# A change to a kernel

A Trainium2 kernel in Tile. Each change is traced through the code before it is run; then its result is given, and at the end why.

## The inputs

From the reference program:

~~~python
D_MODEL = 1024
BATCH = 1
SEQ = 256
DEPTH = 2
N_HEADS = 16
HEAD_DIM = D_MODEL // N_HEADS
ROPE_DIM = HEAD_DIM // 4
ROPE_THETA = 500000.0
ATTN_SCALE = HEAD_DIM ** -0.5
DILATED_PAIRS = ((128, 1), (512, 4), (2048, 16))
N_DIL = len(DILATED_PAIRS)
BAND_BLOCK = 128
MOBA_BLOCK = 256
MOBA_TOPK = 3
MOBA_QCHUNK = 128
D_FF = 2816
CONV_WIDTH = 3
RMS_EPS = 1e-6
N_LAYERS_A = (DEPTH + 1) // 2
N_LAYERS_B = DEPTH // 2
kernel_name = "hybrid_dilated_moba_convffn"
_drawn_inputs = setup_inputs
def setup_inputs(seed: int = 0) -> dict:
    key = jax.random.key(seed)
    ks = jax.random.split(key, 16)
    hd_all = N_HEADS * HEAD_DIM
    def w(k, shape, fan_in):
        return jax.random.normal(k, shape, jnp.float32) * fan_in ** -0.5
    def gain(k, shape):
        return 1.0 + 0.1 * jax.random.normal(k, shape, jnp.float32)
    return {
        'x': jax.random.normal(ks[0], (BATCH, SEQ, D_MODEL), jnp.float32),
        'attn_norm': gain(ks[1], (DEPTH, D_MODEL)),
        'a_w_qkv': w(ks[2], (N_LAYERS_A, D_MODEL, 3 * N_DIL * hd_all), D_MODEL),
        'a_q_norm': gain(ks[3], (N_LAYERS_A, N_DIL, HEAD_DIM)),
        'a_k_norm': gain(ks[4], (N_LAYERS_A, N_DIL, HEAD_DIM)),
        'a_w_o': w(ks[5], (N_LAYERS_A, hd_all, D_MODEL), hd_all),
        'b_w_qkv': w(ks[6], (N_LAYERS_B, D_MODEL, 3 * hd_all), D_MODEL),
        'b_q_norm': gain(ks[7], (N_LAYERS_B, HEAD_DIM)),
        'b_k_norm': gain(ks[8], (N_LAYERS_B, HEAD_DIM)),
        'b_w_o': w(ks[9], (N_LAYERS_B, hd_all, D_MODEL), hd_all),
        'ffn_norm': gain(ks[10], (DEPTH, D_MODEL)),
        'ffn_w_up': w(ks[11], (DEPTH, D_MODEL, 2 * D_FF), D_MODEL),
        'ffn_conv_w': w(ks[12], (DEPTH, CONV_WIDTH, 2 * D_FF), CONV_WIDTH),
        'ffn_conv_b': 0.01 * jax.random.normal(ks[13], (DEPTH, 2 * D_FF), jnp.float32),
        'ffn_w_down': w(ks[14], (DEPTH, D_FF, D_MODEL), D_FF),
    }
def setup_inputs(seed=0):
    import zlib
    import numpy as np
    out = dict(_drawn_inputs(seed))
    spreads = {}
    factors = {'a_q_norm': 2.836,
     'a_k_norm': 2.823,
     'b_q_norm': 3.488,
     'b_k_norm': 3.897,
     'ffn_conv_b': 5.261}
    for name, (base, spread) in spreads.items():
        noise = np.random.default_rng([zlib.crc32(name.encode()), seed]).standard_normal(out[name].shape)
        drawn = base * np.exp(spread * noise) if base else spread * noise
        out[name] = __import__('jax').numpy.asarray(drawn.astype(out[name].dtype))
    for name, factor in factors.items():
        out[name] = (out[name] * factor).astype(out[name].dtype)
    return out
~~~

## The kernel

This version passes the check below.

~~~python
from contextlib import ExitStack
import numpy as np
import concourse.bass as bass
import concourse.tile as tile
from concourse import mybir
from concourse.masks import make_identity
from concourse._compat import with_exitstack
F32 = mybir.dt.float32
F32R = mybir.dt.float32r
I32 = mybir.dt.int32
AF = mybir.ActivationFunctionType
ALU = mybir.AluOpType
AX = mybir.AxisListType
P = 128
D = 1024
S = 256
NH = 16
HD = 64
NG = 3
DFF = 2816
NFB = DFF // P
PK = 8 + 128 + 128 + 2 * 8 * NFB
EPS = 1e-6
HS = 4
SW = HS * HD
NSEC = NH // HS
NEG = -1.0e30
PAIRS = ((128, 1), (512, 4), (2048, 16))
RAW, WB, QB, TB, AHEAD = 4, 8, 5, 6, 5
FINE, WARM = 4, 9
PUMPS = (0, 0, 1, 2, 1, 1, 1, 0, 2, 1, 1)
OUT_UNITS = ((0, 0), (0, 1), (1, 0), (1, 1), (0, 2), (1, 2), (0, 3), (1, 3))
OUT_ORDER = (((1, 0, 0, 1), (1, 1, 0, 1), (2, 0, 2, 3), (0, 1, 2), (1, 0, 4, 5), (0, 0, 6), (0, 0, 7), (0, 1, 3), (1, 1, 4),
              (1, 1, 5), (0, 1, 6), (0, 1, 7)),
             tuple((1, 0, u) for u in range(8)) + tuple((int(u < 6), 1, u) for u in range(8)))
def r32(ap):
    return ap.bitcast(F32)
class Stream:
    def __init__(self, nc, pool, srcs):
        self.nc, self.pool, self.srcs = nc, pool, srcs
        self.raw, self.parts = [], []
        self.taken = self.free = self.done = 0
        self.gone = set()
    def load(self, n=RAW):
        while len(self.raw) < min(len(self.srcs), self.done + n):
            src = self.srcs[len(self.raw)]
            t = self.pool.tile(list(src.shape), F32, name="raw", bufs=RAW)
            if len(src.shape) > 3 and src.shape[2] > 1:
                for i in range(src.shape[1]):
                    self.nc.sync.dma_start(t[:, i], src[:, i])
            else:
                self.nc.sync.dma_start(t, src)
            self.raw.append(t)
    @staticmethod
    def pieces(i):
        return (slice(0, 1), slice(1, 2)) if i < FINE else (slice(None),)
    def start(self, n=1):
        for _ in range(n):
            if len(self.parts) < min(len(self.srcs), self.free + WB):
                raw = self.raw[len(self.parts)]
                hi = self.pool.tile(list(raw.shape), F32R, name="whi", bufs=WB)
                lo = self.pool.tile(list(raw.shape), F32R, name="wlo", bufs=WB)
                for i in self.pieces(len(self.parts)):
                    self.nc.scalar.activation(hi[:, i], raw[:, i], AF.Copy)
                self.parts.append((hi, lo))
    def finish(self, n=WB):
        while self.done < len(self.parts) and n > 0:
            n -= 1
            hi, lo = self.parts[self.done]
            for i in self.pieces(self.done):
                self.nc.vector.tensor_sub(lo[:, i], self.raw[self.done][:, i], r32(hi[:, i]))
            self.done += 1
            self.load()
    def pump(self, n=1):
        self.start(n)
        self.finish()
    def take(self, n):
        while len(self.parts) < self.taken + n:
            k = len(self.parts)
            self.pump()
            assert len(self.parts) > k
        self.taken += n
        return [(i, *self.parts[i]) for i in range(self.taken - n, self.taken)]
    def release(self, *units):
        self.gone.update(u[0] for u in units)
        while self.free in self.gone:
            self.free += 1
@with_exitstack
def trunk_kernel(ctx, tc, x, a_w_qkv, a_w_o, b_w_qkv, b_w_o, ffn_norm, ffn_w_up, ffn_w_down, gains, pack, mask_a, mask_b,
                 x_t, out):
    nc = tc.nc
    cp = ctx.enter_context(tc.tile_pool(name="cp", bufs=1))
    wp = ctx.enter_context(tc.tile_pool(name="wp", bufs=1))
    bp = ctx.enter_context(tc.tile_pool(name="bp", bufs=1))
    sp = ctx.enter_context(tc.tile_pool(name="sp", bufs=1))
    ps = ctx.enter_context(tc.tile_pool(name="ps", bufs=1, space=bass.MemoryType.PSUM))
    ctx.enter_context(tc.manual_schedule())
    def qkv_cols(w, k0, nk, c0, n, stride):
        row = w.shape[1]
        return bass.AP(tensor=w.tensor, offset=w.offset + k0 * P * row + c0,
                       ap=[[row, P], [P * row, nk], [stride, n], [1, SW]])
    def qkv_units(w, ng):
        h3 = ng * NH * HD
        for sec in range(NSEC):
            for g in range(ng):
                c0 = g * NH * HD + sec * SW
                yield from (qkv_cols(w, 2 * u, 2, c0, 2, h3) for u in range(4))
            c0 = 2 * h3 + sec * SW
            if ng == 3:
                yield from (qkv_cols(w, 2 * u, 2, c0, 2, NH * HD) for u in range(4))
                c0 += 2 * NH * HD
            yield from (qkv_cols(w, 4 * u, 4, c0, 1, SW) for u in range(2))
    def out_units(w):
        wv = w.rearrange("(k p) n -> p k n", p=P)
        for n, u in OUT_UNITS:
            yield wv[:, 2 * u:2 * u + 2, n * 512:(n + 1) * 512]
    NPAIR = NFB // 2
    NT = 3
    DOWNS = {f: (2 * f - 4, 2 * f - 3) for f in range(2, NPAIR - NT + 2)}
    def ffn_units(l):
        wu = ffn_w_up[l].rearrange("(k p) n -> p k n", p=P)
        wd = ffn_w_down[l].rearrange("(b p) n -> p b n", p=P)
        for f in range(NPAIR):
            for j in range(2):
                c0 = j * DFF + f * 2 * P
                yield from (wu[:, 4 * h:4 * h + 4, c0:c0 + 2 * P] for h in range(2))
            yield from (wd[:, b, :] for b in DOWNS.get(f, ()))
        for b in range(NFB - 2 * NT, NFB):
            yield wd[:, b, :]
    ws = Stream(nc, wp, [u for l, (q, ng, o) in enumerate(((a_w_qkv[0], NG, a_w_o[0]), (b_w_qkv[0], 1, b_w_o[0])))
                         for it in (qkv_units(q, ng), out_units(o), ffn_units(l)) for u in it])
    now = [0]
    first, pre, mid, post = {}, {}, {}, {}
    def at(table, dt, fn, *args):
        table.setdefault(now[0] + dt, []).append((fn, args))
    def turn(fn, pump=2):
        t = now[0]
        ws.start(min(pump, 1 if len(ws.parts) - ws.taken >= AHEAD else 2))
        for f, a in first.pop(t, ()):
            f(*a)
        ws.finish(1)
        for f, a in pre.pop(t, ()):
            f(*a)
        ws.finish()
        if fn is not None:
            fn()
        for f, a in post.pop(t, ()):
            f(*a)
        now[0] += 1
    xr = cp.tile([P, 2, D], F32, name="xr")
    def gain_row(l):
        g = cp.tile([P, D], F32, name="gain", bufs=1)
        nc.gpsimd.dma_start(g, ffn_norm[l:l + 1, :].to_broadcast([P, D]))
        return g
    def load_T(c, h):
        nc.sync.dma_start(x_T[c][:, h * 512:(h + 1) * 512], x_t[:, c, h * 512:(h + 1) * 512])
    gn = cp.tile([P, 2, 8], F32, name="gn")
    nc.sync.dma_start(gn, gains.rearrange("p (l k) -> p l k", l=2))
    x_T = [xr[:, c, :] for c in range(2)]
    load_T(0, 0)
    ident = cp.tile([P, P], F32, name="ident")
    make_identity(nc, ident)
    ones = cp.tile([P, 1], F32, name="ones")
    nc.gpsimd.memset(ones, 1.0)
    mhalf = cp.tile([P, 2 * HS], F32, name="mhalf")
    nc.gpsimd.memset(mhalf, -0.5)
    ws.load(2)
    load_T(1, 0)
    load_T(0, 1)
    ws.load(3)
    load_T(1, 1)
    ws.load(4)
    pk = cp.tile([P, PK], F32, name="pk")
    nc.sync.dma_start(pk, pack)
    mA = cp.tile([P, 768], F32, name="mA")
    mB = cp.tile([P, 384], F32, name="mB")
    gcol = pk[:, 0:8].rearrange("p (j g) -> p j g", j=2)
    tabs = [pk[:, 8 + 64 * l:72 + 64 * l].rearrange("p (c j d) -> p c j d", c=2, j=2) for l in range(2)]
    gbf = pk[:, 136:264].rearrange("p (m d) -> p m d", d=16)
    cwT = [pk[:, 264 + l * 176:440 + l * 176] for l in range(2)]
    CG = cp.tile([P, 2, 4, 2, 16], F32, name="CG")
    SG = cp.tile([P, 2, 4, 2, 16], F32, name="SG")
    gqk = cp.tile([P, 4], F32, name="gqk")
    def gain_tables():
        for tab, m0, m1 in ((tabs[0], 0, 6), (tabs[1], 6, 8)):
            for c in range(2):
                n = m1 - m0
                g = gbf[:, m0:m1]
                o = CG[:, c].rearrange("p g j d -> p (g j) d")[:, m0:m1]
                nc.gpsimd.tensor_mul(o, tab[:, c, 0:1, :].to_broadcast([P, n, 16]), g)
                o = SG[:, c].rearrange("p g j d -> p (g j) d")[:, m0:m1]
                nc.gpsimd.tensor_mul(o[:, :, 0:8], tab[:, c, 1:2, 0:8].to_broadcast([P, n, 8]), g[:, :, 8:16])
                nc.gpsimd.tensor_mul(o[:, :, 8:16], tab[:, c, 1:2, 8:16].to_broadcast([P, n, 8]), g[:, :, 0:8])
        nc.gpsimd.tensor_mul(gqk, gcol[:, 0, :], gcol[:, 1, :])
        nc.gpsimd.tensor_scalar(gqk, gqk, HD ** -0.5, None, op0=ALU.mult)
        nc.gpsimd.memset(gqk[0:16, :], HD ** -0.5)
        nc.gpsimd.memset(gqk[64:80, :], HD ** -0.5)
    def rsqrt_pool(ssq, scale, eps, keep=None):
        n = ssq.shape[-1]
        v = sp.tile([P, 2 * HS], F32, name="rs_v", bufs=2)[:, 0:n]
        nc.gpsimd.tensor_scalar(v, ssq, scale, eps, op0=ALU.mult, op1=ALU.add)
        y = sp.tile([P, 2 * HS], F32, name="rs_y", bufs=4)[:, 0:n] if keep is None else keep
        nc.gpsimd.tensor_tensor(y, v, mhalf[:, 0:n], op=ALU.pow)
        return y
    class Norm:
        def __init__(self, dst, c):
            self.dst, self.c = dst, c
            self.acc = sp.tile([P, 2], F32, name="nacc", bufs=2)
        def square(self, h):
            junk = sp.tile([P, 512], F32, name="sq", bufs=2)
            nc.scalar.activation(junk, xr[:, self.c, h * 512:(h + 1) * 512], AF.Square,
                                 accum_out=self.acc[:, h:h + 1])
        def flip(self, src, name="acc", bufs=3):
            t = ps.tile([P, 512], F32, name=name, bufs=bufs)
            for k in range(4):
                nc.tensor.transpose(t[:, k * P:(k + 1) * P], src[:, k * P:(k + 1) * P], ident)
            return t
    class FullNorm(Norm):
        def __init__(self, dst, c, gain):
            super().__init__(dst, c)
            self.gain = gain
        def scale(self):
            ssq = sp.tile([P, 1], F32, name="rn_s", bufs=4)
            nc.gpsimd.tensor_add(ssq, self.acc[:, 0:1], self.acc[:, 1:2])
            r = rsqrt_pool(ssq, 1.0 / D, EPS, sp.tile([P, 1], F32, name="rn_r", bufs=4))
            self.xn = []
            for h in range(2):
                xn = bp.tile([P, 512], F32, name="qk", bufs=4)
                sl = slice(h * 512, (h + 1) * 512)
                nc.vector.scalar_tensor_tensor(xn, xr[:, self.c, sl], r, self.gain[:, sl], op0=ALU.mult, op1=ALU.mult)
                self.xn.append(xn)
        def transpose(self, h):
            split_T(self.dst, h * 4, 4, self.c, self.flip(self.xn[h]))
    class LateNorm(Norm):
        def __init__(self, dst, c, gain):
            super().__init__(dst, c)
            self.gain = gain
        def scale(self):
            self.ssq = sp.tile([P, 1], F32, name="rn_s", bufs=4)
            nc.gpsimd.tensor_add(self.ssq, self.acc[:, 0:1], self.acc[:, 1:2])
            self.offset()
            self.factor()
        def offset(self):
            self.eps = sp.tile([P, 1], F32, name="rn_e", bufs=4)
            nc.gpsimd.tensor_scalar(self.eps, self.ssq, EPS / D, EPS * EPS, op0=ALU.mult, op1=ALU.add)
        def factor(self):
            self.r = rsqrt_pool(self.ssq, 1.0 / D, EPS, sp.tile([P, 1], F32, name="rn_r", bufs=4))
        def transpose(self, h):
            xg = bp.tile([P, 512], F32, name="qk", bufs=4)
            t = self.flip(xr[:, self.c, h * 512:(h + 1) * 512], ("S", "PT")[self.c], 2)
            g = self.gain[:, h * 4:h * 4 + 4, None].to_broadcast([P, 4, P])
            nc.vector.tensor_mul(xg.rearrange("p (k t) -> p k t", t=P), t.rearrange("p (k t) -> p k t", t=P), g)
            split_T(self.dst, h * 4, 4, self.c, xg)
    class FirstNorm(LateNorm):
        def __init__(self, dst, c, gain, src, ssq):
            self.dst, self.c, self.gain = dst, c, gain
            self.src, self.ssq, self.sq = src, ssq, []
        def split(self, k0, nk):
            cs = slice(self.c * P, (self.c + 1) * P)
            ks = [(self.dst[:, k, 0, cs], self.dst[:, k, 1, cs], self.src[:, k * P:(k + 1) * P], self.gain[:, k:k + 1])
                  for k in range(k0, k0 + nk)]
            for hi, lo, src, g in ks:
                nc.scalar.activation(hi, src, AF.Copy, scale=g)
            for hi, lo, src, g in ks:
                nc.vector.scalar_tensor_tensor(lo, src, g, r32(hi), op0=ALU.mult, op1=ALU.subtract)
        def square(self, h):
            sq = bp.tile([P, 512], F32, name="qk", bufs=4)
            nc.scalar.activation(sq, self.src[:, h * 512:(h + 1) * 512], AF.Square)
            self.sq.append(sq)
            if h == 1:
                (nc.gpsimd, nc.vector)[self.c].tensor_add(self.sq[0], *self.sq)
        def sums(self):
            acc = ps.tile([P, 512], F32, name="S", bufs=2)[:, 0:1]
            for k in range(4):
                nc.tensor.matmul(acc, self.sq[0][:, k * P:(k + 1) * P], ones, start=(k == 0), stop=(k == 3))
            nc.scalar.activation(self.ssq, acc, AF.Copy)
            self.offset()
    def split_T(dst, k0, nk, c, src_ps, spread=False):
        if spread:
            d = dst[:, k0:k0 + nk].rearrange("p k j (i a c) -> p j c k a i", a=2, c=2)[:, :, c]
            hi, lo = d[:, 0], d[:, 1]
            s = src_ps[:, 0:nk * P].rearrange("p (k a i) -> p k a i", a=2, i=64)
        else:
            cs = slice(c * P, (c + 1) * P)
            hi, lo = dst[:, k0:k0 + nk, 0, cs], dst[:, k0:k0 + nk, 1, cs]
            s = src_ps[:, 0:nk * P].rearrange("p (k t) -> p k t", t=P)
        nc.scalar.activation(hi, s, AF.Copy)
        nc.vector.tensor_sub(lo, s, r32(hi))
    def new_T():
        return cp.tile([P, 8, 2, S], F32R, name="xT", bufs=2)
    def new_acc():
        return ps.tile([P, 512], F32, name="acc", bufs=3)
    def mm3(acc, T, k, c, hi, lo, first, last):
        cs = slice(c * P, (c + 1) * P)
        nc.tensor.matmul(acc, T[:, k, 0, cs], hi, start=first, stop=False)
        nc.tensor.matmul(acc, T[:, k, 1, cs], hi, start=False, stop=False)
        nc.tensor.matmul(acc, T[:, k, 0, cs], lo, start=False, stop=last)
    def attention(xT, norms, ng, g0, mask):
        dil = ng == 3
        moff = 3 * P if dil else P
        aT = new_T()
        def product(n, done):
            nk = 4 // n
            nu = 8 // nk
            box = {}
            def part(c, u):
                def go():
                    if c == 0:
                        box[u] = ws.take(2)
                    if u == 0:
                        box["acc", c] = new_acc()
                    for i, (_, hi, lo) in enumerate(box[u]):
                        if i == 1:
                            for f, a in mid.pop(now[0], ()):
                                f(*a)
                        for kk in range(nk):
                            k = (u + i) * nk + kk
                            mm3(box["acc", c][:, 0:n * SW], xT, k, c, hi[:, kk].rearrange("p j n -> p (j n)"),
                                lo[:, kk].rearrange("p j n -> p (j n)"), k == 0, k == 7)
                    if c == 1:
                        ws.release(*box[u])
                    if u + 2 == nu:
                        done(c, box["acc", c])
                return go
            for c in range(2):
                for u in range(0, nu, 2):
                    yield part(c, u)
        def qk_block(g, res, rq):
            res.append(None)
            def done(c, acc):
                qk = bp.tile([P, 512], F32, name="qk", bufs=4)
                sq = sp.tile([P, 512], F32, name="sq", bufs=2)
                nc.scalar.activation(sq, acc, AF.Square)
                nc.scalar.activation(qk, acc, AF.Copy)
                at(first, 1, head_sums, c, qk, sq)
            def head_sums(c, qk, sq):
                ssq = sp.tile([P, 8], F32, name="qssq", bufs=2)
                nc.vector.tensor_reduce(ssq, sq.rearrange("p (h d) -> p h d", d=HD), axis=AX.X, op=ALU.add)
                rs = rsqrt_pool(ssq, 1.0 / HD, norms[c].eps)
                t4 = qk.rearrange("p (j h d) -> p j h d", j=2, d=HD)
                ra = sp.tile([P, 2, HS, 16], F32, name="ra", bufs=1)
                rb = sp.tile([P, 2, HS, 16], F32, name="rb", bufs=1)
                cg = CG[:, c, g0 + g]
                sg = SG[:, c, g0 + g]
                nc.vector.tensor_mul(ra, t4[:, :, :, 0:16], cg[:, :, None, :].to_broadcast([P, 2, HS, 16]))
                for lo_, hi_ in ((0, 8), (8, 0)):
                    nc.vector.tensor_mul(rb[:, :, :, lo_:lo_ + 8], t4[:, :, :, hi_:hi_ + 8],
                                         sg[:, :, None, lo_:lo_ + 8].to_broadcast([P, 2, HS, 8]))
                nc.vector.tensor_add(t4[:, :, :, 0:16], ra, rb)
                at(first, 1, factors, c, qk, rs)
            def factors(c, qk, rs):
                h0 = 0 if dil else HS
                if not dil:
                    rq[c] = rs
                t3 = qk.rearrange("p (h d) -> p h d", d=HD)[:, h0:]
                nc.vector.tensor_mul(t3, t3, rs[:, h0:, None].to_broadcast([P, 8 - h0, HD]))
                at(post, 1, transpose, c, qk)
            def transpose(c, qk):
                if c == 0:
                    if dil and g > 0:
                        res[g] = [bp.tile([P, 2, 2, P], F32R, name="t0", bufs=TB) for _ in range(2)]
                    elif dil:
                        res[g] = [*(bp.tile([P, 2, 2, S], F32R, name="kT", bufs=QB) for _ in range(2)),
                                  bp.tile([P, 2, S], F32R, name="kL", bufs=2)]
                    else:
                        res[g] = (bp.tile([P, 2, 2, P], F32R, name="t0", bufs=TB),
                                  bp.tile([P, 2, 2, P], F32R, name="t0", bufs=TB),
                                  bp.tile([P, 2, 2, S], F32R, name="kT", bufs=QB))
                tp = new_acc()
                for i in range(4):
                    nc.tensor.transpose(tp[:, i * P:(i + 1) * P], qk[:, i * P:(i + 1) * P], ident)
                q = tp[:, 0:2 * P].rearrange("p (r t) -> p r t", r=2)
                k = tp[:, 2 * P:4 * P].rearrange("p (r t) -> p r t", r=2)
                gk = gqk[:, g0 + g:g0 + g + 1]
                cs = slice(c * P, (c + 1) * P)
                copies, subs = [], []
                def plain(t0):
                    copies.extend(((r32(t0[:, 0]), q, 1.0), (r32(t0[:, 1]), k, gk)))
                def split(hi, lo, src, scale):
                    copies.append((hi, src, 1.0 if scale is None else scale))
                    subs.append((hi, lo, src, scale))
                if dil and g > 0:
                    plain(res[g][c])
                elif dil:
                    qT, kT, kL = res[g]
                    for e in range(2):
                        r, o = slice(e * HD, e * HD + HD), slice(HD - e * HD, P - e * HD)
                        copies.append((kT[r, e, :, cs], k[r], gk[r]))
                        copies.append((qT[r, e, :, cs], q[r], 1.0))
                        subs.append((kT[r, e, :, cs], kL[r, :, cs], k[r], gk[r]))
                        subs.append((qT[r, e, :, cs], qT[o, e, :, cs], q[r], None))
                        at(post, 4 + e, nc.gpsimd.tensor_copy, kT[o, e, :, cs], kT[r, e, :, cs])
                else:
                    t0, q1, kT = res[g]
                    split(kT[:, :, 0, cs], kT[:, :, 1, cs], k, gk)
                    if c == 0:
                        plain(t0)
                    else:
                        split(q1[:, 0], q1[:, 1], q, None)
                for o, src, scale in copies:
                    nc.scalar.activation(o, src, AF.Copy, scale=scale)
                at(first, 1, second_parts, subs)
            def second_parts(subs):
                for hi, lo, src, scale in subs:
                    if scale is None:
                        nc.vector.tensor_sub(lo, src, r32(hi))
                    else:
                        nc.vector.scalar_tensor_tensor(lo, src, scale, r32(hi), op0=ALU.mult, op1=ALU.subtract)
            yield from product(2, done)
        def v_block(n, res):
            def done(c, acc):
                rt = norms[c].r
                if n == 2 or not dil:
                    res[c] = [bp.tile([P, SW], F32, name="v1", bufs=4)]
                    nc.scalar.activation(res[c][0], acc[:, 0:SW], AF.Copy, scale=rt)
                if n == 2:
                    t = bp.tile([P, 2, SW], F32, name="v2", bufs=3)
                    res[c].append(t)
                    for a in range(2):
                        r = slice(a * 64, (a + 1) * 64)
                        nc.scalar.activation(t[r, a], acc[r, SW:2 * SW], AF.Copy, scale=rt[r])
                elif dil:
                    t = res[c][1]
                    for a in range(2):
                        r = slice(a * 64, (a + 1) * 64)
                        nc.scalar.activation(t[64 - a * 64:128 - a * 64, a], acc[r, 0:SW], AF.Copy, scale=rt[r])
            yield from product(n, done)
        O = {}
        def step_A(sec, c, heads, qkT, v, rq):
            S2 = [ps.tile([P, 512], F32, name="S", bufs=2) for _ in range(2)]
            n = 3 * P if dil else (c + 1) * P
            cs = slice(c * P, (c + 1) * P)
            for i in range(0, len(heads), 2):
                two = [(S2[h % 2], i // 2 * n, slice(h % 2 * HD, h % 2 * HD + HD), h // 2) for h in heads[i:i + 2]]
                if not dil and c == 0:
                    t0 = qkT[0][0]
                    for s2, o, rows, pr in two:
                        nc.tensor.matmul(s2[:, o:o + n], r32(t0[rows, 0, pr]), r32(t0[rows, 1, pr]),
                                         start=True, stop=True)
                    continue
                if dil:
                    qT, kT, kL = qkT[0]
                    for e, (s2, o, rows, pr) in enumerate(two):
                        nc.tensor.matmul(s2[:, o:o + S], qT[:, e, pr, cs], kT[:, e, pr], start=True, stop=False)
                    for e, (s2, o, rows, pr) in enumerate(two):
                        nc.tensor.matmul(s2[:, o:o + S], qT[rows, e, pr, cs], kL[rows, pr], start=False, stop=True)
                else:
                    for a, b in ((0, 0), (1, 0), (0, 1)):
                        for s2, o, rows, pr in two:
                            nc.tensor.matmul(s2[:, o:o + S], qkT[0][1][rows, a, pr], qkT[0][2][rows, pr, b],
                                             start=(a + b == 0), stop=(b == 1))
                if dil:
                    for a in range(2):
                        r = slice(a * 64, (a + 1) * 64)
                        for j in range(2):
                            t = qkT[1 + (a + j) % 2][c]
                            for s2, o, rows, pr in two:
                                oj = o + S + j * 64
                                nc.tensor.matmul(s2[r, oj:oj + 64], r32(t[rows, 0, pr, r]), r32(t[rows, 1, pr, r]),
                                                 start=True, stop=True)
            at(first, 1, step_E, sec, c, heads, v, rq, S2, n)
        def step_E(sec, c, heads, v, rq, S2, n):
            den = sp.tile([P, 4], F32, name="den", bufs=2)
            sm = bp.tile([P, 768], F32, name="sm", bufs=2)
            mx = sp.tile([P, 4], F32, name="mx", bufs=2)
            nb_ = sp.tile([P, 4], F32, name="nbias", bufs=2)
            m = len(heads)
            for i, h in enumerate(heads):
                o = i // 2 * n
                nc.vector.tensor_tensor_reduce(
                    out=sm[:, i * n:(i + 1) * n], in0=S2[h % 2][:, o:o + n], in1=mask[:, c * moff:c * moff + n],
                    op0=ALU.add, op1=ALU.max, scale=1.0, scalar=-3.0e38, accum_out=mx[:, i:i + 1])
            if dil:
                nc.vector.tensor_scalar_mul(nb_[:, 0:m], mx[:, 0:m], -1.0)
            else:
                f = rq[c][:, heads[0]:heads[0] + m]
                nc.vector.scalar_tensor_tensor(nb_[:, 0:m], mx[:, 0:m], -1.0, f, op0=ALU.mult, op1=ALU.mult)
            for i, h in enumerate(heads):
                sl = slice(i * n, (i + 1) * n)
                nc.scalar.activation(sm[:, sl], sm[:, sl], AF.Exp, bias=nb_[:, i:i + 1],
                                     scale=1.0 if dil else rq[c][:, h:h + 1], accum_out=den[:, i:i + 1])
            at(first, 1, step_R, heads, sm, den, n)
            at(post, 1 if dil or sec < NSEC - 1 else 2, step_T, sec, c, heads, v, sm, n)
        def step_R(heads, sm, den, n):
            rd = sp.tile([P, 4], F32, name="rd", bufs=2)
            nc.vector.reciprocal(rd[:, 0:len(heads)], den[:, 0:len(heads)])
            for i in range(len(heads)):
                sl = slice(i * n, (i + 1) * n)
                nc.vector.tensor_scalar(sm[:, sl], sm[:, sl], rd[:, i:i + 1], None, op0=ALU.mult)
        def step_T(sec, c, heads, v, sm, n):
            tot = n * len(heads)
            Tp = [ps.tile([P, 512], F32, name="PT", bufs=2) for _ in range((tot + 511) // 512)]
            for b in range(tot // P):
                o = b % 4 * P
                nc.tensor.transpose(Tp[b // 4][:, o:o + P], sm[:, b * P:(b + 1) * P], ident)
            at(pre, 1, step_V, sec, c, heads, v, Tp, tot)
        def step_V(sec, c, heads, v, Tp, tot):
            pT = bp.tile([P, 768], F32, name="pT", bufs=2)
            for i, t in enumerate(Tp):
                w = min(512, tot - i * 512)
                nc.scalar.activation(pT[:, i * 512:i * 512 + w], t[:, 0:w], AF.Copy)
            at(post, 1, step_C, sec, c, heads, v, pT)
        def step_C(sec, c, heads, v, pT):
            if heads[0] == 0:
                O[sec, c] = ps.tile([P, 512], F32, name="O", bufs=1)
            nblk = 3 if dil else c + 1
            for i in range(0, len(heads), 2):
                blocks = [(b, slice(0, P), v[b][0]) for b in range(2 if dil else nblk)]
                if dil:
                    blocks[1:1] = [(2, slice(a * 64, a * 64 + 64), v[c][1][:, a]) for a in range(2)]
                for n, (b, q, vb) in enumerate(blocks):
                    for j, h in enumerate(heads[i:i + 2]):
                        o, p = h // 2 * P, ((i + j) * nblk + b) * P
                        nc.tensor.matmul(O[sec, c][j * HD:(j + 1) * HD, o + q.start:o + q.stop],
                                         vb[:, h * HD:(h + 1) * HD], pT[:, p + q.start:p + q.stop],
                                         start=(n == 0), stop=(n == len(blocks) - 1))
            if heads[-1] == HS - 1:
                at(first, 1, split_T, aT, sec * 2, 2, c, O[sec, c], dil)
        if dil:
            plan = [(13, 0, (0, 1)), (17, 0, (2, 3)), (22, 1, (0, 1)), (26, 1, (2, 3))]
            last = [(13, 0, (0, 1)), (14, 0, (2, 3)), (15, 1, (0, 1)), (16, 1, (2, 3))]
        else:
            plan = [(5, 0, (0, 1, 2, 3)), (7, 1, (0, 1)), (9, 1, (2, 3))]
            last = [(5, 0, (0, 1, 2, 3)), (9, 1, (0, 1)), (11, 1, (2, 3))]
        pumps = PUMPS if dil else (2, 0, 0, 2, 1, 2)
        for sec in range(NSEC):
            qk, v, rq = [], [None, None], {}
            for s, c, heads in (plan if sec < NSEC - 1 else last):
                at(post, s + (1 if sec == 0 and ng == 1 and c == 1 else 0), step_A, sec, c, heads, qk, v, rq)
            gens = [qk_block(g, qk, rq) for g in range(ng)] + ([v_block(2, v)] if ng == 3 else []) + [v_block(1, v)]
            fns = [fn for gen in gens for fn in gen]
            if sec == 0:
                fns[0:5] = [fns[i] for i in ((0, 2, 1, 3, 4) if dil else (0, 1, 4, 2, 3))]
            for i, fn in enumerate(fns):
                turn(fn, pumps[i] if sec == 0 and i < len(pumps) else 2)
        return aT
    def out_proj(l, aT, dst):
        gain = gain_row(l)
        acc, units = {}, {}
        norms = [FullNorm(dst, c, gain) for c in range(2)]
        def piece(c, *idx):
            def go():
                for n, u in idx:
                    if c == 0:
                        units[n, u] = ws.take(1)[0]
                    _, hi, lo = units[n, u]
                    if u == 0:
                        acc[c, n] = ps.tile([P, 512], F32, name="acc" if c == 0 else "S", bufs=3 - c)
                    for kk in range(2):
                        k = 2 * u + kk
                        mm3(acc[c, n], aT, k, c, hi[:, kk], lo[:, kk], k == 0, k == 7)
                    if c == 1:
                        ws.release(units[n, u])
                    if u == 3:
                        sl = xr[:, c, n * 512:(n + 1) * 512]
                        nc.vector.tensor_add(sl, acc[c, n], sl)
                        norms[c].square(n)
                        if n == 1:
                            norms[c].scale()
                            if c == 0:
                                at(post, 3, norms[c].transpose, 0)
                                at(post, 3, norms[c].transpose, 1)
            return go
        for pump, c, *us in OUT_ORDER[l]:
            turn(piece(c, *(OUT_UNITS[u] for u in us)), pump)
        at(mid, 1, norms[1].transpose, 0)
        at(post, 1, norms[1].transpose, 1)
    def ffn(xT, l, end):
        cw = cwT[l]
        dacc = []
        acts, dw = {}, {}
        st0 = [{"acc": ps.tile([P, 512], F32, name="PT", bufs=2)} for _ in range(2)]
        box = {}
        def first_up(c, j):
            def go():
                if c == 0:
                    box[j] = ws.take(2)
                if j == 0:
                    box["acc"] = new_acc()
                acc = box["acc"]
                for k in range(8):
                    if k == 4:
                        for f, a in mid.pop(now[0], ()):
                            f(*a)
                    _, hi, lo = box[j][k // 4]
                    mm3(acc[:, j * S:(j + 1) * S], xT, k, c, hi[:, k % 4], lo[:, k % 4], k == 0, k == 7)
                if c == 1:
                    ws.release(*box[j])
                if j == 1:
                    u = bp.tile([P, 512], F32, name="qk", bufs=4)
                    nc.scalar.activation(u, acc, AF.Copy)
                    at(post, 1, flip, c, u)
            return go
        def flip(c, u):
            for j in range(2):
                for e in range(2):
                    o = e * S + c * P
                    nc.tensor.transpose(st0[j]["acc"][:, o:o + P], u[:, j * S + e * P:j * S + e * P + P], ident)
            if c == 1:
                for j in range(2):
                    st0[j]["t"] = bp.tile([P, 512], F32, name="qk", bufs=4)
                    at(pre, 1 + 2 * j, conv, 0, j, st0[j])
        def up(f, j, e, st):
            def go():
                if e == 0:
                    st["u"], st["acc"] = ws.take(2), new_acc()
                    st["t"] = bp.tile([P, 512], F32, name="qk", bufs=4)
                o = st["acc"][:, e * S:(e + 1) * S]
                for k in range(8):
                    _, hi, lo = st["u"][k // 4]
                    es = slice(e * P, (e + 1) * P)
                    nc.tensor.matmul(o, hi[:, k % 4, es], xT[:, k, 0], start=(k == 0), stop=False)
                    nc.tensor.matmul(o, hi[:, k % 4, es], xT[:, k, 1], start=False, stop=False)
                    nc.tensor.matmul(o, lo[:, k % 4, es], xT[:, k, 0], start=False, stop=(k == 7))
                if e == 1:
                    ws.release(*st["u"])
                    at(first if f == NPAIR - 1 and j else pre, 1, conv, f, j, st)
            return go
        def conv(f, j, st):
            t = st["t"]
            us = [st["acc"][:, e * S:(e + 1) * S] for e in range(2)]
            ts = [t[:, e * S:(e + 1) * S] for e in range(2)]
            bs = [j * NFB + 2 * f + e for e in range(2)]
            for u, o, b in zip(us, ts, bs):
                nc.scalar.activation(o, u, AF.Identity, bias=cw[:, 132 + b:133 + b], scale=cw[:, 88 + b:89 + b])
            for d, first_tap in ((1, 44), (2, 0)):
                for u, o, b in zip(us, ts, bs):
                    nc.vector.scalar_tensor_tensor(o[:, d:S], u[:, 0:S - d], cw[:, first_tap + b:first_tap + b + 1],
                                                   o[:, d:S], op0=ALU.mult, op1=ALU.add)
            if j == 0:
                nc.scalar.activation(st["t"], st["t"], AF.Silu)
                acts[f] = st["t"]
            else:
                g = acts[f]
                nc.vector.tensor_mul(g, g, st["t"])
                ah = bp.tile([P, 2, 512], F32R, name="kT", bufs=QB)
                nc.scalar.activation(ah[:, 0], g, AF.Copy)
                nc.vector.tensor_sub(ah[:, 1], g, r32(ah[:, 0]))
                acts[f] = ah
        def down(b, c, ns=(0, 1)):
            f, e = divmod(b, 2)
            cs = slice(e * S + c * P, e * S + (c + 1) * P)
            if not dacc:
                dacc.extend([ps.tile([P, 512], F32, name=t, bufs=2) for _ in range(2)] for t in ("S", "PT"))
            if b not in dw:
                dw[b] = ws.take(1)[0]
            _, hi, lo = dw[b]
            for n in ns:
                o = dacc[c][n]
                sl = slice(n * 512, (n + 1) * 512)
                nc.tensor.matmul(o, acts[f][:, 0, cs], hi[:, sl], start=(b == 0), stop=False)
                nc.tensor.matmul(o, acts[f][:, 1, cs], hi[:, sl], start=False, stop=False)
                nc.tensor.matmul(o, acts[f][:, 0, cs], lo[:, sl], start=False, stop=(b == NFB - 1))
            if c == 1 and ns[-1] == 1:
                ws.release(dw[b])
        def downs(b):
            def go():
                for c in range(2):
                    down(b, c)
            return go
        for c in range(2):
            for j in range(2):
                turn(first_up(c, j), c + j)
        for f in range(1, NPAIR):
            for j in range(2):
                st = {}
                for e in range(2):
                    turn(up(f, j, e, st), 1 if f == 1 and (j, e) != (1, 0) else 2)
                    if j == 1 and f in DOWNS:
                        turn(downs(DOWNS[f][e]))
        rest = list(range(NFB - 2 * NT, NFB))
        def tail(c, bs, ns):
            def go():
                for b in bs:
                    down(b, c, ns)
                if bs[-1] == NFB - 1:
                    for n in ns:
                        end(c, n, dacc[c][n])
            return go
        for pump, c, b, *ns in ((1, 0, 0, 0, 1), (1, 0, 2, 0, 1), (0, 1, 0, 0, 1), (2, 0, 4, 0), (1, 0, 4, 1),
                                (0, 1, 2, 0, 1), (0, 1, 4, 0), (0, 1, 4, 1)):
            turn(tail(c, rest[b:b + 2], ns), pump)
    xT = new_T()
    ssq = sp.tile([P, 2], F32, name="rn_s2", bufs=1)
    norms = [FirstNorm(xT, c, gn[:, 0], x_T[c], ssq[:, c:c + 1]) for c in range(2)]
    def factors():
        r = rsqrt_pool(ssq, 1.0 / D, EPS, sp.tile([P, 2], F32, name="rn_r2", bufs=1))
        for c in range(2):
            norms[c].r = r[:, c:c + 1]
    def ready(n):
        for h in range(2):
            n.transpose(h)
    def unit():
        ws.start(1)
        ws.finish(1)
    warm = ps.tile([P, 512], F32, name="PT", bufs=2)
    nc.scalar.activation(sp.tile([P, 512], F32, name="sq", bufs=2)[:, 0:P], ident, AF.Copy)
    for i in range(WARM):
        nc.tensor.matmul(warm[:, 0:P], ident, ident, start=True, stop=True)
    norms[0].split(0, 2)
    unit()
    norms[0].split(2, 2)
    unit()
    norms[1].split(0, 4)
    for h in range(2):
        norms[0].square(h)
    norms[0].split(4, 4)
    def second_halves():
        unit()
        norms[1].split(4, 4)
        unit()
        for h in range(2):
            norms[1].square(h)
    at(post, 0, gain_tables)
    at(mid, 1, second_halves)
    at(mid, 2, norms[0].sums)
    at(mid, 3, norms[1].sums)
    at(post, 6, factors)
    at(post, 6, nc.sync.dma_start, mA, mask_a)
    at(post, 20, nc.sync.dma_start, mB, mask_b)
    aT = attention(xT, norms, NG, 0, mA)
    for c in range(2):
        nc.gpsimd.dma_start(xr[:, c, :], x[0, c * P:(c + 1) * P, :])
    xT = new_T()
    out_proj(0, aT, xT)
    xT2 = new_T()
    norms2 = [LateNorm(xT2, c, gn[:, 1]) for c in range(2)]
    def end0(c, n, acc):
        sl = xr[:, c, n * 512:(n + 1) * 512]
        nc.vector.tensor_add(sl, acc, sl)
        norms2[c].square(n)
        if n == 1:
            norms2[c].scale()
            if c == 0:
                at(post, 1, ready, norms2[0])
    ffn(xT, 0, end0)
    at(pre, 2, ready, norms2[1])
    aT = attention(xT2, norms2, 1, 3, mB)
    xT = new_T()
    out_proj(1, aT, xT)
    def end1(c, n, acc):
        m = 2 if c and n else 1
        w = 512 // m
        for i in range(m):
            sl = slice(n * 512 + i * w, n * 512 + (i + 1) * w)
            nc.vector.tensor_add(xr[:, c, sl], acc[:, i * w:(i + 1) * w], xr[:, c, sl])
            nc.sync.dma_start(out[0, c * P:(c + 1) * P, sl], xr[:, c, sl])
    ffn(xT, 1, end1)
_INS = ["x", "a_w_qkv", "a_w_o", "b_w_qkv", "b_w_o", "ffn_norm", "ffn_w_up", "ffn_w_down"]
def _transposed(x):
    return x[0][_classes()].reshape(2, P, 8, P).transpose(3, 0, 2, 1).reshape(P, 2, 8 * P)
def _gains(norm):
    return norm.reshape(-1, P).T
def _rope():
    f = np.float32
    inv = f(500000.0) ** (-np.arange(0, 16, 2, dtype=f) / f(16))
    ang = np.arange(S, dtype=f)[:, None] * inv.astype(f)[None, :]
    cos, sin = np.cos(ang).astype(f), np.sin(ang).astype(f)
    return np.stack([np.concatenate([cos, cos], 1), np.concatenate([-sin, sin], 1)], 1)
def _pack(a_q_norm, a_k_norm, b_q_norm, b_k_norm, ffn_conv_w, ffn_conv_b):
    g = np.stack([np.concatenate([a_q_norm[0], b_q_norm]), np.concatenate([a_k_norm[0], b_k_norm])])
    col = np.tile(g.transpose(2, 0, 1).reshape(HD, 8), (2, 1))
    rope = _rope().reshape(S, 32)
    tab = [r.reshape(2, P, 32).transpose(1, 0, 2).reshape(P, 64) for r in (rope[_classes()], rope)]
    rows = np.broadcast_to(g[:, :, 0:16].transpose(1, 0, 2).reshape(1, 128), (P, 128))
    taps = np.concatenate([ffn_conv_w, ffn_conv_b[:, None]], 1).reshape(2, 4 * 2 * NFB, P)
    return np.concatenate([col, *tab, rows, taps[0].T, taps[1].T], 1)
def _classes():
    return np.concatenate([np.arange(r, S, 4) for r in (0, 2, 1, 3)])
def _constants():
    f = np.float32
    t = np.arange(S)[:, None]
    s = np.arange(S)[None, :]
    d = t - s
    ms = [np.where((d >= 0) & (d % dil == 0) & (d <= w), f(0), f(NEG)).astype(f) for w, dil in PAIRS]
    o = _classes()
    mask_a = []
    for c in range(2):
        q = o[c * P:(c + 1) * P]
        mask_a.append(ms[0][q][:, o])
        A, B = q[:64], q[64:]
        mask_a.append(np.block([[ms[1][A][:, A], ms[2][A][:, A]], [ms[2][B][:, B], ms[1][B][:, B]]]))
    mask_a = np.concatenate(mask_a, 1)
    caus = np.where(d >= 0, f(0), f(NEG)).astype(f)
    mask_b = np.concatenate([caus[:P, :P], caus[P:, :]], 1)
    return {"mask_a": mask_a, "mask_b": mask_b}
def kernel(**inputs):
    import concourse.bacc as _bacc
    from concourse.bass_utils import run_bass_kernel_spmd as _run
    nc = _bacc.Bacc("TRN2", target_bir_lowering=False, num_devices=1)
    arrays, args = {}, []
    inputs = {k: np.asarray(v) for k, v in inputs.items()}
    small = ("a_q_norm", "a_k_norm", "b_q_norm", "b_k_norm", "ffn_conv_w", "ffn_conv_b")
    more = {"gains": _gains(inputs["attn_norm"]), "pack": _pack(*(inputs[k] for k in small)), **_constants(), "x_t": _transposed(inputs["x"])}
    for name in _INS + list(more):
        a = np.ascontiguousarray(more[name] if name in more else inputs[name])
        arrays[f"in_{name}_dram"] = a
        args.append(nc.dram_tensor(f"in_{name}_dram", a.shape, mybir.dt.from_np(a.dtype), kind="ExternalInput").ap())
    args.append(nc.dram_tensor("out_0_dram", (1, S, D), F32, kind="ExternalOutput").ap())
    with tile.TileContext(nc) as tc:
        trunk_kernel(tc, *args)
    r = _run(nc, [arrays], core_ids=[0])
    return r.results[0]["out_0_dram"]
~~~

## The check

Each version is built for the chip and then run in the instruction-level simulator with its race detector on. The run must end, and the outputs must be finite and agree with the reference within bounds. A version can fail by a data race, a semaphore race, a deadlock, NaN or inf, wrong values, a read of memory that it has not written, or a refusal by the build. The simulator fills memory that was never written with NaN and refuses most reads of bytes that still belong to an earlier tile. Tile gives a tile its slot at its first write; tiles of one tag take their slots in the order in which the code first writes them, while other ready work may be reordered; a deadlock over slots is found when the kernel is built.

## Change 1, to the kernel above

~~~diff
--- before.py
+++ after.py
@@ -29,6 +29,7 @@
 RAW, WB, QB, TB, AHEAD = 4, 8, 5, 6, 5
 FINE, WARM = 4, 9
 PUMPS = (0, 0, 1, 2, 1, 1, 1, 0, 2, 1, 1)
+V_TURN = {3: (0, 2), 1: (0, 3)}
 OUT_UNITS = ((0, 0), (0, 1), (1, 0), (1, 1), (0, 2), (1, 2), (0, 3), (1, 3))
 OUT_ORDER = (((1, 0, 0, 1), (1, 1, 0, 1), (2, 0, 2, 3), (0, 1, 2), (1, 0, 4, 5), (0, 0, 6), (0, 0, 7), (0, 1, 3), (1, 1, 4),
               (1, 1, 5), (0, 1, 6), (0, 1, 7)),
@@ -109,7 +110,9 @@
             if ng == 3:
                 yield from (qkv_cols(w, 2 * u, 2, c0, 2, NH * HD) for u in range(4))
                 c0 += 2 * NH * HD
-            yield from (qkv_cols(w, 4 * u, 4, c0, 1, SW) for u in range(2))
+            if sec in V_TURN[ng]:
+                yield from (qkv_cols(w, 2 * u, 2, 2 * h3 + (2 * NH * HD if ng == 3 else 0) + sec // 2 * 2 * SW, 2, SW)
+                            for u in range(4))
     def out_units(w):
         wv = w.rearrange("(k p) n -> p k n", p=P)
         for n, u in OUT_UNITS:
@@ -120,7 +123,8 @@
     def ffn_units(l):
         wu = ffn_w_up[l].rearrange("(k p) n -> p k n", p=P)
         wd = ffn_w_down[l].rearrange("(b p) n -> p b n", p=P)
-        for f in range(NPAIR):
+        yield from (qkv_cols(ffn_w_up[l], 2 * u, 2, 0, 2, DFF) for u in range(4))
+        for f in range(1, NPAIR):
             for j in range(2):
                 c0 = j * DFF + f * 2 * P
                 yield from (wu[:, 4 * h:4 * h + 4, c0:c0 + 2 * P] for h in range(2))
@@ -299,9 +303,7 @@
         dil = ng == 3
         moff = 3 * P if dil else P
         aT = new_T()
-        def product(n, done):
-            nk = 4 // n
-            nu = 8 // nk
+        def product(done):
             box = {}
             def part(c, u):
                 def go():
@@ -313,17 +315,17 @@
                         if i == 1:
                             for f, a in mid.pop(now[0], ()):
                                 f(*a)
-                        for kk in range(nk):
-                            k = (u + i) * nk + kk
-                            mm3(box["acc", c][:, 0:n * SW], xT, k, c, hi[:, kk].rearrange("p j n -> p (j n)"),
+                        for kk in range(2):
+                            k = (u + i) * 2 + kk
+                            mm3(box["acc", c], xT, k, c, hi[:, kk].rearrange("p j n -> p (j n)"),
                                 lo[:, kk].rearrange("p j n -> p (j n)"), k == 0, k == 7)
                     if c == 1:
                         ws.release(*box[u])
-                    if u + 2 == nu:
+                    if u == 2:
                         done(c, box["acc", c])
                 return go
             for c in range(2):
-                for u in range(0, nu, 2):
+                for u in (0, 2):
                     yield part(c, u)
         def qk_block(g, res, rq):
             res.append(None)
@@ -406,25 +408,37 @@
                         nc.vector.tensor_sub(lo, src, r32(hi))
                     else:
                         nc.vector.scalar_tensor_tensor(lo, src, scale, r32(hi), op0=ALU.mult, op1=ALU.subtract)
-            yield from product(2, done)
-        def v_block(n, res):
+            yield from product(done)
+        def new_v():
+            return bp.tile([P, 2, SW], F32, name="v2", bufs=4)
+        def v_first(res):
             def done(c, acc):
                 rt = norms[c].r
-                if n == 2 or not dil:
-                    res[c] = [bp.tile([P, SW], F32, name="v1", bufs=4)]
-                    nc.scalar.activation(res[c][0], acc[:, 0:SW], AF.Copy, scale=rt)
-                if n == 2:
-                    t = bp.tile([P, 2, SW], F32, name="v2", bufs=3)
-                    res[c].append(t)
-                    for a in range(2):
-                        r = slice(a * 64, (a + 1) * 64)
-                        nc.scalar.activation(t[r, a], acc[r, SW:2 * SW], AF.Copy, scale=rt[r])
-                elif dil:
+                t = res[c][1] if res[c] else new_v()
+                res[c] = [bp.tile([P, SW], F32, name="v1", bufs=4), t]
+                nc.scalar.activation(res[c][0], acc[:, 0:SW], AF.Copy, scale=rt)
+                for a in range(2):
+                    r = slice(a * 64, (a + 1) * 64)
+                    nc.scalar.activation(t[r, a], acc[r, SW:2 * SW], AF.Copy, scale=rt[r])
+            yield from product(done)
+        def v_last(both):
+            def done(c, acc):
+                rt = norms[c].r
+                if not dil:
+                    t = new_v()
+                    nc.scalar.activation(t, acc.rearrange("p (s n) -> p s n", s=2), AF.Copy, scale=rt)
+                for i, res in enumerate(both):
+                    if not dil:
+                        res[c] = [t[:, i]]
+                        continue
+                    if not res[c]:
+                        res[c] = [None, new_v()]
                     t = res[c][1]
                     for a in range(2):
                         r = slice(a * 64, (a + 1) * 64)
-                        nc.scalar.activation(t[64 - a * 64:128 - a * 64, a], acc[r, 0:SW], AF.Copy, scale=rt[r])
-            yield from product(n, done)
+                        nc.scalar.activation(t[64 - a * 64:128 - a * 64, a], acc[r, i * SW:(i + 1) * SW], AF.Copy,
+                                             scale=rt[r])
+            yield from product(done)
         O = {}
         def step_A(sec, c, heads, qkT, v, rq):
             S2 = [ps.tile([P, 512], F32, name="S", bufs=2) for _ in range(2)]
@@ -521,13 +535,15 @@
             last = [(13, 0, (0, 1)), (14, 0, (2, 3)), (15, 1, (0, 1)), (16, 1, (2, 3))]
         else:
             plan = [(5, 0, (0, 1, 2, 3)), (7, 1, (0, 1)), (9, 1, (2, 3))]
-            last = [(5, 0, (0, 1, 2, 3)), (9, 1, (0, 1)), (11, 1, (2, 3))]
+            last = [(7, 0, (0, 1, 2, 3)), (9, 1, (0, 1)), (11, 1, (2, 3))]
         pumps = PUMPS if dil else (2, 0, 0, 2, 1, 2)
+        vs = [[None, None] for _ in range(NSEC)]
         for sec in range(NSEC):
-            qk, v, rq = [], [None, None], {}
-            for s, c, heads in (plan if sec < NSEC - 1 else last):
-                at(post, s + (1 if sec == 0 and ng == 1 and c == 1 else 0), step_A, sec, c, heads, qk, v, rq)
-            gens = [qk_block(g, qk, rq) for g in range(ng)] + ([v_block(2, v)] if ng == 3 else []) + [v_block(1, v)]
+            qk, v, rq = [], vs[sec], {}
+            for s, c, heads in last if sec == NSEC - 1 or sec == 0 and not dil else plan:
+                at(post, s, step_A, sec, c, heads, qk, v, rq)
+            gens = [qk_block(g, qk, rq) for g in range(ng)] + ([v_first(v)] if dil else [])
+            gens += [v_last(vs[sec // 2 * 2:sec // 2 * 2 + 2])] if sec in V_TURN[ng] else []
             fns = [fn for gen in gens for fn in gen]
             if sec == 0:
                 fns[0:5] = [fns[i] for i in ((0, 2, 1, 3, 4) if dil else (0, 1, 4, 2, 3))]
@@ -571,24 +587,24 @@
         acts, dw = {}, {}
         st0 = [{"acc": ps.tile([P, 512], F32, name="PT", bufs=2)} for _ in range(2)]
         box = {}
-        def first_up(c, j):
+        def first_up(c, i):
             def go():
                 if c == 0:
-                    box[j] = ws.take(2)
-                if j == 0:
+                    box[i] = ws.take(2)
+                if i == 0:
                     box["acc"] = new_acc()
-                acc = box["acc"]
-                for k in range(8):
-                    if k == 4:
+                for k in range(4 * i, 4 * i + 4):
+                    if k % 4 == 2:
                         for f, a in mid.pop(now[0], ()):
                             f(*a)
-                    _, hi, lo = box[j][k // 4]
-                    mm3(acc[:, j * S:(j + 1) * S], xT, k, c, hi[:, k % 4], lo[:, k % 4], k == 0, k == 7)
+                    _, hi, lo = box[i][k // 2 % 2]
+                    mm3(box["acc"], xT, k, c, hi[:, k % 2].rearrange("p j n -> p (j n)"),
+                        lo[:, k % 2].rearrange("p j n -> p (j n)"), k == 0, k == 7)
                 if c == 1:
-                    ws.release(*box[j])
-                if j == 1:
+                    ws.release(*box[i])
+                if i == 1:
                     u = bp.tile([P, 512], F32, name="qk", bufs=4)
-                    nc.scalar.activation(u, acc, AF.Copy)
+                    nc.scalar.activation(u, box["acc"], AF.Copy)
                     at(post, 1, flip, c, u)
             return go
         def flip(c, u):
~~~

### Trace

1. Hunks in order.
 - `V_TURN`: new constant, sections (0, 2) for layer A and (0, 3) for layer B.
 - `qkv_units`: the last V columns come as four [P,2,2,256] units covering two sections (tags raw, whi, wlo).
 - `ffn_units`: pair 0 becomes four units with column stride DFF.
 - `product`: fixed at two k-blocks per unit and two turns per c.
 - `v_block` becomes `v_first` and `v_last`; v2 goes from 3 to 4 buffers; layer B's V moves from v1 to v2.
 - Plan: `last` for B starts at 7 and also serves B's section 0; `vs` is shared across sections.
 - `first_up`: loops over k halves and fills all 512 columns of one acc bank.

2. Do weights and consumers agree? For A, offset `2 * h3 + 2 * NH * HD + sec // 2 * 2 * SW` is V group 2, and stride SW over two gives sections 0,1 or 2,3. For B at section 3, `3 // 2 * 2 * SW` = 512, so sections 2,3. `both` is `vs[sec // 2 * 2:sec // 2 * 2 + 2]`, the same pair, with `acc[r, i * SW:...]` matching. The generator order is qk, v_first, v_last, as in the stream. Every unit is still 4096 bytes per partition.

3. `first_up`: for i=0, k=0..3, index `k // 2 % 2` gives 0,0,1,1 and `k % 2` gives 0,1,0,1. For i=1, k=4..7 gives the same. The unit holds columns 0..255 and DFF..DFF+255, so acc has gate in 0..255 and up in 256..511, which is what `flip` reads. One group has `k == 0` start and `k == 7` stop. Transposes of norms[1] come at ffn turn 1 (mid and post), before c=1 starts at turn 2. Closed.

4. Layer A turns. Section lengths are 20, 16, 20, 16 (old 4×18), starts 0, 20, 36, 56. In section 0 v_first is done at 13 and 15, v_last at 17 and 19. The first step_A at post 13 gives E 14, T 15, V 16, C post 17. C needs `v[0][0]`, `v[1][0]` (13, 15) and both halves of `v[0][1]`; the second half is written in turn 17's fn, before post. c=1's first C is at 26. Section 1's `[None, new_v()]` is completed by `t = res[c][1] if res[c]` before its C at 37. In section 3 (56) v_first ends at 69 and 71, and the first C is at 73. No half of v2 is read unwritten.

5. Are A's slots still free with shorter sections? v2: s0c0, s0c1, s1c0, s1c1 fill four slots. Section 2 writes at 49, 51, 53, 55, over tiles last read at 21, 30, 41, 50. t0 (six): before section n+1's g2 c0 at start+12, section n's c=0 tiles are last read, at 17 against 28; before g2 c1 at 30, its c=1 tiles, at 26. kT (five) and kL (two) reuse tiles two sections old. O: the last split of a section is at 31, and the next C is at 33 or later. All free.

6. A into out_proj, which now begins at section 3's relative turn 16 instead of 18. The last step_A is at post 16, and its E is in `first` of 17. out_proj's c=1 S tile is first written in the fn of 17, after E. aT k=6,7 for c=0 are split at 19 and used at 21; for c=1 at 21 and used at 26. Closed.

7. Layer B turns: lengths 8, 4, 4, 8, starts 0, 8, 12, 16. Section 0's order is 0,1,4,2,3,5,6,7, so takes happen at turns 0,1,2,5 in stream order; qk units are released at 3 and 4, so eight whi slots suffice. acc: tp at post 4 gets the first qk slot, and v c=1 at turn 6 gets qk c=1's, emptied at 4. Enough with three.

8. Section 2 of B has its V computed in section 3. v_last runs at 20..23, done(0) in turn 21's fn, done(1) in 23's. Section 2's step_A at 17, 19, 21 gives C at post 21, 23, 25. c=0 needs only v[0], written in that turn before post; c=1 at 23 likewise. Does section 3 hold? A is at 23, 25, 27, C at 28, 30, 32, splits at 29 and 33; out_proj from 24 uses c=0's k=6 at 30 and c=1's at 38. Closed.

9. With four-turn sections, section 1's third step_A (8+9) and section 2's first (12+5) both land in post 17. Each writes two S tiles and S has two. Is that a cycle? PE order is A1, A2, then T, C. A2 waits for E1's reads. `first[18]` order is head_sums, E1, E2, split_T, since entries are appended in order. E1 needs only A1 and the sm slot of E14, freed by T at post 15. E2 needs E16's sm, freed by T behind A2, but E1 precedes E2 on VectorE. So E1, A2, T, E2: acyclic.

10. The same pair meets at post 21: C1 finishes O[1,1] and C2 begins O[2,0], while O has one slot. C2 waits for split_T at `first[22]`. Before that on ScalarE and VectorE stand only weight splits and E of step_A 21, whose matmuls precede C1 on PE. split_T1 needs only C1 and comes before split_T2. Acyclic. The slot is merely freed by code written later; ready work on ScalarE and VectorE can proceed past it. How `manual_schedule` treats this is not visible.

11. Other tags at that crowding: two PT at T19, with V16 and V18 having emptied both; two pT at V20, after C17 and C19. rs_y (four): section 2's c0 at 14 replaces one last read at 8, section 3's c1 at 20 one last read at 18.

12. Space, bytes per partition with 32-byte padding.
 - cp: 8192+4096+64+512+32+32+2464+3072+1536+1024+1024+32+32768 = 54848.
 - wp: 16384+32768+32768 = 81920.
 - bp: 8192 qk, 12288 t0, 20480 kT, 4096 kL, 4096 v1, 8192 v2, 6144 sm, 6144 pT = 69632.
 - sp: 4096+1024 plus small tiles 1024 = 6144.
 - Total 212544. The Trainium skill's SBUF page gives about 208 KiB usable, so about 300 bytes remain. It fits, narrowly. PSUM stays at acc 3, S 2, PT 2, O 1 = 8 banks.

13. Operand legality: `nc.scalar.activation(t, acc.rearrange(...), scale=rt)` reads fp32 PSUM and writes SBUF with a [P,1] scale, which ScalarE takes per its skill page. `t[:, i]` is [P,256] and serves `vb[:, h * HD:...]`. Four-dimensional loads go through `src[:, i]`, as their third dimension is 2.

14. Weighing: values, coverage of v2 and turn order all hold. The riskiest new access is C of section 2, c=0 at post 21, which reads V finished in that very turn and takes the sole O bank; `fn()` before `post` and split_T1 ahead of split_T2 close it. Residual risks are a slot deadlock at build from turns 17 and 21, then the about 300 bytes of room. A pass is the likelier outcome.

Verdict before the run: it passes the check (chance of passing: 75 in 100).

### Result

The version passed the check.

## Why change 1 passed

A near version read memory that it had not written, or went out of bounds:

~~~text
RuntimeError: Attempt to read data for sbuf tensor xT_3016 (id: 560) accessed memory that's potentially conflicting with
  - xT_107 (line 292, id: 21)
~~~

From that version to this one:

~~~diff
--- before.py
+++ after.py
@@ -30,4 +30,5 @@
 FINE, WARM = 4, 9
 PUMPS = (0, 0, 1, 2, 1, 1, 1, 0, 2, 1, 1)
+V_TURN = {3: (0, 2), 1: (0, 3)}
 OUT_UNITS = ((0, 0), (0, 1), (1, 0), (1, 1), (0, 2), (1, 2), (0, 3), (1, 3))
 OUT_ORDER = (((1, 0, 0, 1), (1, 1, 0, 1), (2, 0, 2, 3), (0, 1, 2), (1, 0, 4, 5), (0, 0, 6), (0, 0, 7), (0, 1, 3), (1, 1, 4),
@@ -110,6 +111,7 @@
                 yield from (qkv_cols(w, 2 * u, 2, c0, 2, NH * HD) for u in range(4))
                 c0 += 2 * NH * HD
-            if sec % 2 == 0:
-                yield from (qkv_cols(w, 2 * u, 2, c0, 2, SW) for u in range(4))
+            if sec in V_TURN[ng]:
+                yield from (qkv_cols(w, 2 * u, 2, 2 * h3 + (2 * NH * HD if ng == 3 else 0) + sec // 2 * 2 * SW, 2, SW)
+                            for u in range(4))
     def out_units(w):
         wv = w.rearrange("(k p) n -> p k n", p=P)
@@ -533,15 +535,14 @@
             last = [(13, 0, (0, 1)), (14, 0, (2, 3)), (15, 1, (0, 1)), (16, 1, (2, 3))]
         else:
-            plan = [(7, 0, (0, 1, 2, 3)), (9, 1, (0, 1)), (11, 1, (2, 3))]
-            odd = [(5, 0, (0, 1, 2, 3)), (7, 1, (0, 1)), (9, 1, (2, 3))]
-            last = [(5, 0, (0, 1, 2, 3)), (9, 1, (0, 1)), (11, 1, (2, 3))]
+            plan = [(5, 0, (0, 1, 2, 3)), (7, 1, (0, 1)), (9, 1, (2, 3))]
+            last = [(7, 0, (0, 1, 2, 3)), (9, 1, (0, 1)), (11, 1, (2, 3))]
         pumps = PUMPS if dil else (2, 0, 0, 2, 1, 2)
         vs = [[None, None] for _ in range(NSEC)]
         for sec in range(NSEC):
             qk, v, rq = [], vs[sec], {}
-            for s, c, heads in last if sec == NSEC - 1 else odd if sec % 2 and not dil else plan:
+            for s, c, heads in last if sec == NSEC - 1 or sec == 0 and not dil else plan:
                 at(post, s, step_A, sec, c, heads, qk, v, rq)
             gens = [qk_block(g, qk, rq) for g in range(ng)] + ([v_first(v)] if dil else [])
-            gens += [v_last(vs[sec:sec + 2])] if sec % 2 == 0 else []
+            gens += [v_last(vs[sec // 2 * 2:sec // 2 * 2 + 2])] if sec in V_TURN[ng] else []
             fns = [fn for gen in gens for fn in gen]
             if sec == 0:
@@ -594,5 +595,5 @@
                     box["acc"] = new_acc()
                 for k in range(4 * i, 4 * i + 4):
-                    if k == 2:
+                    if k % 4 == 2:
                         for f, a in mid.pop(now[0], ()):
                             f(*a)
~~~

The easiest place to break was the re-split `first_up`. `out_proj` queues `at(mid, 1, norms[1].transpose, 0)`, which falls on the second `first_up` turn, c=0 with i=1. There k runs 4..7, so the table is emptied only because `k % 4 == 2` holds at k=6. That transpose writes xT k=0..3 of c=1, and the next turn, c=1 with i=0, reads exactly those.

The near version tested `k == 2`, which no k in 4..7 meets. `mid` was never popped at that turn and half of c=1 stayed unwritten; `post` still wrote k=4..7. `new_T` has `bufs=2`: attention's `xT` and `aT` come first, so `out_proj`'s target is the third tile and takes over the first one's bytes. The message fits: a read of xT_3016 over bytes of xT_107; that this is the c=1, k=0..3 half is likely, as the message names no region. In the kernel before the change each turn ran all eight k, so `k == 4` was met in every turn.

The deciding rule, that most reads of bytes that still belong to an earlier tile are refused, is the checker's; the missed trigger follows from the code.

On a chip. No chip run of this version is shown, and a pass in the simulator leaves that open.

The trace in hindsight. The forecast was right. Step 3 decided this place: it puts the norms[1] transposes at ffn turn 1, before c=1 reads at turn 2. It never tested the guard `k % 4 == 2` against k=4..7, the line the near version got wrong, and step 14 named another access as riskiest. Step 5 has one slip: kT "reuse tiles two sections old". In the rotation it assumes, with two kT tiles a section and five slots, section 3's first takes one three sections old; it is still free. Recounted, the turns in steps 4 to 11 and the 212544 bytes in step 12 hold. The pass settles the build doubts over turns 17 and 21 and over space. Step 10 rested on unseen `manual_schedule` behaviour.

To carry over. When a loop that fires deferred work on one index value is split across turns, evaluate that condition over the index range of the very turn the work is queued for, and check that it fires before the first reader.
